# A change to a kernel

A Trainium2 kernel in Tile. Each change is traced through the code before it is run; then its result is given, and at the end why.

## The inputs

From the reference program:

~~~python
D_MODEL = 2048
BATCH = 1
SEQ = 256
DEPTH = 1
GRID_W = 64
D_MIX = D_MODEL
NH_A = 4
DH_A = D_MIX // 2 // NH_A
W_A = NH_A * DH_A
NH_B = 8
DH_B = (D_MIX - W_A) // NH_B
W_B = NH_B * DH_B
CHUNK = 64
WIN_ROWS_MAX = 8
WIN_COLS = 16
D_FF = ((8 * D_MODEL // 3 + 255) // 256) * 256
CONV_W = 3
N_MOD = 6
N_GATES = 4 * NH_A
IN_SIZES = (W_A, W_A, W_A, W_A, N_GATES, W_B, W_B, W_B)
IN_COLS = sum(IN_SIZES)
IN_SPLITS = tuple(int(s) for s in np.cumsum(IN_SIZES)[:-1])
EPS = 1e-6
DEPTH_2 = 2
N_MIXERS = 2
N_A = (DEPTH_2 + N_MIXERS - 1) // N_MIXERS
N_B = DEPTH_2 // N_MIXERS
NORM_EPS = 1e-6
SGU_BLOCK = 128
SGU_WIDTH = 2 * D_MODEL
SGU_GROUPS = 16
SGU_GROUP_DIM = SGU_WIDTH // SGU_GROUPS
MLA_HEADS = 16
Q_LORA_RANK = 448
KV_LORA_RANK = 512
QK_NOPE_DIM = 128
QK_ROPE_DIM = 64
V_HEAD_DIM = 128
MLA_WIDTH = MLA_HEADS * V_HEAD_DIM
ROPE_THETA = 10000.0
Q_BLOCK = 128
_drawn_inputs = setup_inputs
def setup_inputs(seed=0):
    out = dict(first_inputs(seed))
    for name, value in second_inputs(seed + 1).items():
        if name != "x":
            out[name + "_2"] = value
    return out
def setup_inputs(seed=0):
    import zlib
    import numpy as np
    out = dict(_drawn_inputs(seed))
    spreads = {}
    factors = {'g_norm1': 8.0,
     'g_head_a': 8.0,
     'rpb': 8.0,
     'g_norm2': 8.0,
     'conv_b': 8.0,
     'ada_b_2': 3.246,
     'post_g_2': 2.752,
     'sgu_norm_g_2': 6.012,
     'sgu_b_s_2': 5.077,
     'mla_q_norm_g_2': 8.0,
     'mla_kv_norm_g_2': 3.817}
    for name, (base, spread) in spreads.items():
        noise = np.random.default_rng([zlib.crc32(name.encode()), seed]).standard_normal(out[name].shape)
        drawn = base * np.exp(spread * noise) if base else spread * noise
        out[name] = __import__('jax').numpy.asarray(drawn.astype(out[name].dtype))
    for name, factor in factors.items():
        out[name] = (out[name] * factor).astype(out[name].dtype)
    return out
~~~

## The kernel

This version passes the check below. Parts that the changes do not touch are left out, as marked.

~~~python
from contextlib import ExitStack
import numpy as np
import concourse.bass as bass
import concourse.tile as tile
from concourse import mybir
from concourse._compat import with_exitstack
F32 = mybir.dt.float32
F32R = mybir.dt.float32r
AF = mybir.ActivationFunctionType
ALU = mybir.AluOpType
AX = mybir.AxisListType
PSUM = bass.MemoryType.PSUM
P = 128
S = 256
NB = 2
D = 2048
KD = D // P
DFF = 5632
KF = DFF // P
NCOL = 1024
KSUB = 2
PAIR = 2
EPS = 1e-6
EXP_SET = "natural_log_exp_and_others"
C_ID, C_UP, C_LO, C_WIN, C_COS, C_SIN, C_REV, C_ALL = 0, 128, 256, 384, 448, 512, 576, 704
def constants():
    c = np.zeros((P, C_ALL), np.float32)
    r = np.arange(P)
    c[:, C_ID:C_ID + P] = np.eye(P)
# ... lines 30 to 35 left out
    c[:, C_WIN:C_WIN + 64] = np.tile(np.where(inside, 0.0, 1e30), (2, 1))
# ... lines 37 to 43 left out
def net(ctx: ExitStack, tc: tile.TileContext, I, out: bass.AP, until=None):
    nc = tc.nc
    V, A, G, T, SY = nc.vector, nc.scalar, nc.gpsimd, nc.tensor, nc.sync
    def pool(name, bufs=1, stack=ctx, **kw):
        return stack.enter_context(tc.tile_pool(name=name, bufs=bufs, **kw))
    keep = pool("keep")
    wp = pool("wp")
    sm = pool("sm")
    ps = pool("ps", space=PSUM)
    def mm_bank():
        return ps.tile([P, 512], F32, tag="mm", name="mm", bufs=6)
    def ms_bank():
        return ps.tile([P, 512], F32, tag="ms", name="ms", bufs=2)
    def small(n, tag, bufs=4):
        return sm.tile([P, n], F32, tag=tag, name=tag, bufs=bufs)
    st_pool = [None]
    def stage8():
        return st_pool[0].tile([P, NB, NCOL], F32, tag="b8", name="b8", bufs=1)
    def scratch_hT():
        return keep.tile([P, 4, D], F32, tag="hT", name="scr")
    def w512(tag="w512", bufs=4):
        return sm.tile([P, 512], F32, tag=tag, name=tag, bufs=bufs)
    A.preload_act_table_set(EXP_SET)
    cst = keep.tile([P, C_ALL], F32, name="cst")
    vecT = keep.tile([P, 352 + 32], F32, name="vecT")
    x = keep.tile([P, NB, D], F32, name="x")
    ones = keep.tile([P, P], F32, name="ones")
    mhalf = keep.tile([P, 8], F32, name="mhalf")
    adaT = keep.tile([P, 12, KD], F32, name="adaT")
    cond = keep.tile([P, 2 * KD], F32, name="cond")
    mods = keep.tile([P, 5, KD], F32, name="mods")
    ident = cst[:, C_ID:C_ID + P]
    flip = cst[:, C_REV:C_REV + P]
    ones_r = keep.tile([P, P], F32R, name="ones_r")
    V.memset(ones, 1.0)
    V.tensor_copy(ones_r, ones)
    V.memset(mhalf, -0.5)
    rows = sm.tile([P, 4, P], F32, tag="w512", name="rows", bufs=4)
    G.memset(rows, 0.0)
    SY.dma_start(out=rows[0:16, 3, :], in_=I["c"].rearrange("o (k p) -> (o k) p", p=P))
    SY.dma_start(out=rows[16:32, 3, :], in_=I["c_2"].rearrange("o (k p) -> (o k) p", p=P))
    SY.dma_start(out=cst, in_=I["cst"])
    def fm(name, row0, blk, n, width=P, src=None):
        src = I[name] if src is None else src
        A.dma_start(out=rows[row0:row0 + n, blk, 0:width], in_=src)
    def load_vectors():
        flat = lambda n, p=P: I[n].rearrange("o (k p) -> (o k) p", p=p)
        fm("g_norm1", 0, 0, 16, src=flat("g_norm1"))
        fm("g_norm2", 16, 0, 16, src=flat("g_norm2"))
        fm("pre_g_2", 32, 0, 32, src=flat("pre_g_2"))
        fm("g_head_a", 64, 0, 8, src=flat("g_head_a"))
        fm("kv", 72, 0, 4, src=flat("mla_kv_norm_g_2"))
        fm("qn", 76, 0, 4, width=112, src=flat("mla_q_norm_g_2", 112))
        fm("bs", 80, 0, 16, src=I["sgu_b_s_2"][0])
        fm("gf", 96, 0, 16, src=I["g_final"].rearrange("(k p) -> k p", p=P))
        cw = I["conv_w"][0].rearrange("j (k p) -> (j k) p", p=P)
        fm("cw", 0, 1, 128, src=cw[0:128])
        fm("cw", 0, 2, 4, src=cw[128:132])
        fm("cb", 4, 2, 44, src=flat("conv_b"))
        fm("pg", 48, 2, 32, src=flat("post_g_2"))
        fm("ng", 80, 2, 32, src=flat("sgu_norm_g_2"))
    def transpose_vectors():
        pt = ms_bank()
        for b in range(3):
            n = (112, 128, 112)[b]
            T.transpose(pt[:, 112 * b + (16 if b == 2 else 0):][:, :n], rows[0:n, b, :], ident[0:n, 0:n])
        V.tensor_copy(vecT[:, 0:352], pt[:, 0:352])
    def vec(r0, n, blk=0):
        base = (0, 112, 240)[blk] + r0
        return vecT[:, base:base + n]
    load_vectors()
    pc = ms_bank()
    T.transpose(pc[:, 0:32], rows[0:32, 3, :], ident[0:32, 0:32])
    cT = small(32, "s32")
    V.tensor_copy(cT, pc[:, 0:32])
    e32 = small(32, "s32")
    A.activation(e32, cT, AF.Exp, scale=-1.0)
    V.tensor_scalar(out=e32, in0=e32, scalar1=1.0, scalar2=None, op0=ALU.add)
    V.reciprocal(e32, e32)
    V.tensor_mul(cond, cT, e32)
    def raw_tile():
        return wp.tile([P, KSUB * NCOL], F32, tag="raw", name="raw", bufs=4)
    ada_sets = [("w_ada", "b_ada", 0, j, 0) for j in range(6)] + [
        ("ada_w_2", "ada_b_2", l, j, 16) for l in range(2) for j in range(3)]
    def ada_unit(si, c0, width, new_raw):
        wn, bn, l, j, k0 = ada_sets[si]
        n0 = j * D + c0
        acc = wp.tile([P, NCOL], F32, tag="acc", name="acc", bufs=2)[:, 0:width]
        G.memset(acc, 0.0)
        SY.dma_start(out=acc[0:1, :], in_=I[bn][l:l + 1, n0:n0 + width])
        kpp = KSUB * NCOL // width
        for kp in range(KD // kpp):
            raw = new_raw().rearrange("p (k n) -> p k n", k=kpp)
            SY.dma_start(out=raw, in_=I[wn][l, kp * kpp * P:(kp + 1) * kpp * P, n0:n0 + width]
                         .rearrange("(k p) n -> p k n", p=P))
            for k in range(kpp):
                kb = kp * kpp + k
                V.scalar_tensor_tensor(out=acc, in0=raw[:, k, :], scalar=cond[:, k0 + kb:k0 + kb + 1], in1=acc,
                                       op0=ALU.mult, op1=ALU.add)
            if kp == KD // kpp - 1:
                pf = ms_bank()
                nb = width // P
                for b in range(nb):
                    T.matmul(pf[:, b:b + 1], lhsT=acc[:, b * P:(b + 1) * P], rhs=ones[:, 0:1], start=True, stop=True)
                V.tensor_copy(adaT[:, si, c0 // P:c0 // P + nb], pf[:, 0:nb])
            yield
    def ada_gen():
        for si in range(2, len(ada_sets)):
            for half in range(2):
                yield from ada_unit(si, half * NCOL, NCOL, raw_tile)
    ada = ada_gen()
    ada_state = {"done": 0, "credit": 0.0, "rate": 0.0, "head": None}
    def ada_step():
        try:
            next(ada)
            ada_state["done"] += 1
        except StopIteration:
            ada_state["rate"] = 0.0
    def ada_until(nsets):
        while ada_state["done"] < (nsets - 2) * 16:
            ada_step()
    def tick(amount):
        if ada_state["head"]:
            return ada_state["head"](amount)
        ada_state["credit"] += amount * ada_state["rate"]
        while ada_state["credit"] >= 1.0:
            ada_state["credit"] -= 1.0
            ada_step()
    def per_load(nn):
        return 4 if nn <= 512 else 2
    def products(ready, banks, nb, nk):
        for b in range(NB):
            bs = slice(b * P, (b + 1) * P)
            for k, pr, hi, lo, xh, xl in ready:
                for w, a, st, sp in ((hi, xh, k == 0, False), (lo, xh, False, False), (hi, xl, False, k == nk - 1)):
                    for c, bank in enumerate(banks[b]):
                        T.matmul(bank[:, 0:nb], lhsT=a[0:pr, bs], rhs=w[:, c * nb:(c + 1) * nb], start=st, stop=sp)
    def stream(W, ks, supers, lhs, evac, pre=None):
        gi = 0
        for groups in supers:
            banks = [[[mm_bank() for _ in range(nn // nb)] for _ in range(NB)] for _, nn, nb in groups]
            step = max(per_load(nn) for _, nn, _ in groups)
            for i0 in range(0, len(ks), step):
                if pre is not None:
                    pre(i0)
                for g, (n0, nn, nb) in enumerate(groups):
                    kpp = per_load(nn)
                    units, ready = 0, []
                    for i in range(i0, min(i0 + step, len(ks)), kpp):
                        m = min(kpp, len(ks) - i)
                        r0, pr = ks[i]
                        raw = raw_tile()
                        rv = raw[0:pr, 0:m * nn].rearrange("p (k n) -> p k n", k=m)
                        SY.dma_start(out=rv, in_=W[r0:r0 + m * pr, n0:n0 + nn].rearrange("(k p) n -> p k n", p=pr))
                        u = max(1, kpp // KSUB)
                        for k0 in range(0, m, u):
                            ku = min(u, m - k0)
                            hi = wp.tile([P, NCOL], F32R, tag="hi", name="hi", bufs=3)
                            lo = wp.tile([P, NCOL], F32R, tag="lo", name="lo", bufs=3)
                            src = raw[0:pr, k0 * nn:(k0 + ku) * nn]
                            A.copy(hi[0:pr, 0:ku * nn], src)
                            V.tensor_tensor(out=lo[0:pr, 0:ku * nn], in0=src, in1=hi[0:pr, 0:ku * nn].bitcast(F32),
                                            op=ALU.subtract)
                            for k in range(ku):
                                xh, xl = lhs(i + k0 + k, gi + g)
                                ready.append((i + k0 + k, pr, hi[0:pr, k * nn:(k + 1) * nn],
                                              lo[0:pr, k * nn:(k + 1) * nn], xh, xl))
                            units += 1
                            if units == PAIR or i + k0 + ku == min(i0 + step, len(ks)):
                                products(ready, banks[g], nb, len(ks))
                                units, ready = 0, []
                        tick(m * nn / (KSUB * NCOL))
            for g, (n0, nn, nb) in enumerate(groups):
                evac(gi, n0, banks[g])
                gi += 1
    def kblocks(rows_, p=P):
        return [(i * p, p) for i in range(rows_ // p)]
    def cgroups(c0, n, width=NCOL, nb=512):
        return [[(c0 + i * width, width, nb)] for i in range(n // width)]
    def cgroups_tail(c0, n):
        return cgroups(c0, n - NCOL) + cgroups(c0 + n - NCOL, NCOL, 512)
    def split_lhs(spool, srcT, order=None):
        have = {}
        def get(i, gi):
            if i % 2 == 0:
                kb = order[i] if order else i
                n = min(2, srcT.shape[1] - kb)
                h = spool.tile([P, 2, S], F32R, tag="sh", name="sh", bufs=3)
                l = spool.tile([P, 2, S], F32R, tag="sl", name="sl", bufs=3)
                A.copy(h[:, 0:n], srcT[:, kb:kb + n, :])
                V.tensor_tensor(out=l[:, 0:n], in0=srcT[:, kb:kb + n, :], in1=h[:, 0:n].bitcast(F32), op=ALU.subtract)
                have[0] = (h, l)
            h, l = have[0]
            return h[:, i % 2, :], l[:, i % 2, :]
        return get
    def row_bc(cols, dst):
        n = cols.shape[1]
        ch = sm.tile([P, 2, n], F32R, tag="ch", name="ch", bufs=2)
        V.tensor_copy(ch[:, 0], cols)
        V.tensor_tensor(out=ch[:, 1], in0=cols, in1=ch[:, 0].bitcast(F32), op=ALU.subtract)
        for c in range(0, n, 4):
            pt = ms_bank()
            for part in range(2):
                dg = sm.tile([P, 512], F32R, tag="w512", name="dg", bufs=4)
                V.tensor_tensor(out=dg.rearrange("p (a b) -> p a b", a=4),
                                in0=ident.unsqueeze(1).to_broadcast([P, 4, P]),
                                in1=ch[:, part, c:c + 4].bitcast(F32).unsqueeze(2).to_broadcast([P, 4, P]), op=ALU.mult)
                T.matmul(pt, lhsT=ones_r, rhs=dg, start=part == 0, stop=part == 1)
            A.copy(dst[:, c * P:(c + 4) * P], pt)
    def row_load(src, n0, n, dst):
        SY.dma_start(out=dst, in_=bass.AP(tensor=src.tensor, offset=n0, ap=[[0, P], [1, n]]))
    def rsqrt_mean(dst, sums, n, width):
        V.tensor_scalar(out=dst, in0=sums, scalar1=1.0 / n, scalar2=EPS, op0=ALU.mult, op1=ALU.add)
        G.tensor_tensor(out=dst, in0=dst, in1=mhalf[:, 0:width], op=ALU.pow)
    def ssq_acc(src, acc):
        j = w512("junk", 1)
        A.activation(j[:, 0:src.shape[-1]], src, AF.Square, accum_out=acc)
    def fold(parts):
        s = small(2, "s2")
        V.tensor_reduce(out=s, in_=parts, axis=AX.X, op=ALU.add)
        return s
    def to_hT(r, a, b, hh, hl, chunks=range(4), busy=False):
        for c in chunks:
            xs = sm.tile([P, NB, 512], F32, tag="xs", name="xs", bufs=2)
            for t in range(NB):
                V.tensor_scalar(out=xs[:, t], in0=x[:, t, c * 512:(c + 1) * 512], scalar1=r[:, t:t + 1], scalar2=None,
                                op0=ALU.mult)
            for k2 in range(2):
                pt = ms_bank()
                for k in range(2):
                    for t in range(NB):
                        T.transpose(pt[:, k * S + t * P:][:, :P], xs[:, t, (2 * k2 + k) * P:][:, :P], ident)
                kb = 4 * c + 2 * k2
                ht = w512()
                for k in range(2):
                    A.activation(ht[:, k * S:(k + 1) * S], pt[:, k * S:(k + 1) * S], AF.Identity,
                                 scale=a[:, kb + k:kb + k + 1], bias=b[:, kb + k:kb + k + 1])
                h3 = ht.rearrange("p (k s) -> p k s", k=2)
                (A.copy if busy else V.tensor_copy)(hh[:, kb:kb + 2, :], h3)
                V.tensor_tensor(out=hl[:, kb:kb + 2, :], in0=h3, in1=hh[:, kb:kb + 2, :].bitcast(F32), op=ALU.subtract)
    def new_hT():
        h = keep.tile([P, 2, KD, S], F32R, tag="hT", name="hT")
        return h[:, 0], h[:, 1]
    def scale_plus_one(dst, sc, g):
        V.scalar_tensor_tensor(out=dst, in0=sc, scalar=1.0, in1=g, op0=ALU.add, op1=ALU.mult)
    def evac_tm(banks, dst, nb=512, scale=None):
        for t in range(NB):
            for c, bk in enumerate(banks[t]):
                d = dst[:, t, c * nb:(c + 1) * nb]
                if scale is not None:
                    A.mul(d, bk[:, 0:nb], scale)
                elif c % 2:
                    V.tensor_copy(d, bk[:, 0:nb])
                else:
                    A.copy(d, bk[:, 0:nb])
    def transpose_pair(src, col, width=P, perm=None):
        pt = ms_bank()
        for k in range(2):
            for t in range(NB):
                T.transpose(pt[0:width, k * S + t * P:][:, :P], src[:, t, col + k * width:][:, :width], perm or ident)
        return pt
    def finish(t):
        with ExitStack():
            for b in range(NB):
                SY.dma_start(out=out[0, b * P:(b + 1) * P, :], in_=t[:, b, :])
    s0 = ctx.enter_context(ExitStack())
    head = pool("head", stack=s0)
    def head_raw():
        return head.tile([P, KSUB * NCOL], F32, tag="raw", name="raw", bufs=5)
    hh, hl = new_hT()
    r1 = small(2, "r1", 1)
    def load_x():
        for t in range(NB):
            SY.dma_start(out=x[:, t, :], in_=I["x"][0, t * P:(t + 1) * P, :])
        transpose_vectors()
        parts = small(8, "ssq")
        for t in range(NB):
            for c in range(4):
                ssq_acc(x[:, t, c * 512:(c + 1) * 512], parts[:, t * 4 + c:t * 4 + c + 1])
        rsqrt_mean(r1, fold(parts.rearrange("p (t c) -> p t c", t=NB)), D, 2)
    def head_gen():
        for q in range(4):
            for si in (1, 0):
                for _ in ada_unit(si, q * 512, 512, head_raw):
                    yield
            qs = slice(4 * q, 4 * q + 4)
            scale_plus_one(mods[:, 0, qs], adaT[:, 1, qs], vec(0, 16)[:, qs])
            to_hT(r1, mods[:, 0], adaT[:, 0], hh, hl, [q], busy=True)
            if q == 3:
                s0.close()
            yield
    head_steps = head_gen()
    head_state = {"n": 0, "credit": 0.0}
    def head_to(n):
        while head_state["n"] < n:
            next(head_steps)
            head_state["n"] += 1
    def head_part(i0):
        if i0 == 0:
            head_to(5)
            load_x()
        head_to(9 * (i0 // 4 + 1))
    def head_tick(amount):
        head_state["credit"] += 3.0 * amount
        n = min(int(head_state["credit"]), 36 - head_state["n"])
        head_state["credit"] -= n
        head_to(head_state["n"] + n)
    W = I["w_in"][0]
    s1 = ctx.enter_context(ExitStack())
    s2 = ExitStack()
    env = {}
    def open_stage_one():
        env["cat"] = pool("cat", stack=s1, reuse_waits="tile").tile([P, KD, S], F32, name="catT")
        env["f8"] = st_pool[0] = pool("f8", stack=s1.enter_context(s2), reuse_waits="tile")
    def fm_tile(name):
        if name not in env:
            env[name] = env["f8"].tile([P, 8, S], F32, tag="f8", name=name, bufs=4)
        return env[name]
    def tm_tile(name):
        return env["f8"].tile([P, NB, NCOL], F32, tag="f8", name=name, bufs=4)
    def lhs_h(i, gi):
        return hh[:, i, :], hl[:, i, :]
    def evac_fm(name, first=0, scale=None, perm=None):
        def go(gi, n0, banks):
            dstT = fm_tile(name)
            st = stage8()
            evac_tm(banks, st, scale=scale)
            for k in range(0, 4 * len(banks[0]), 2):
                pt = transpose_pair(st, k * P, perm=perm)
                (A.copy if k % 4 else V.tensor_copy)(dstT[:, first + k:first + k + 2, :].rearrange("p k s -> p (k s)"), pt)
        return go
    QB = dict(scale=-P ** -0.5, perm=flip)
    def evac_first(gi, n0, banks):
        if gi == 0:
            open_stage_one()
            evac_fm("kbT")(gi, n0, banks)
        else:
            evac_fm("qbT", 4, **QB)(gi, n0, banks)
    ada_state["head"] = head_tick
    stream(W, kblocks(D), [[(5136, NCOL, 512), (4624, 512, 512)]], lhs_h, evac_first, pre=head_part)
    ada_state.update(rate=0.81, head=None)
    bg = keep.tile([P, 16], F32, name="bg")
    gt = keep.tile([P, NB, 4, 4], F32, name="gt")
    SY.dma_start(out=bg, in_=bass.AP(tensor=I["b_gates"].tensor, offset=0, ap=[[0, P], [1, 16]]))
    def evac_gates(gi, n0, banks):
        for t in range(NB):
            V.tensor_tensor(out=gt[:, t].rearrange("p a b -> p (a b)"), in0=banks[t][0][:, 0:16], in1=bg, op=ALU.add)
        st = stage8()
        for t in range(NB):
            A.mul(st[:, t, 0:248], banks[t][0][:, 16:264], QB["scale"])
            A.mul(st[:, t, 248:512], banks[t][1][:, 0:264], QB["scale"])
        for k in range(0, 4, 2):
            pt = transpose_pair(st, k * P, perm=flip)
            (A.copy if k % 4 else V.tensor_copy)(fm_tile("qbT")[:, k:k + 2, :].rearrange("p k s -> p (k s)"), pt)
    stream(W, kblocks(D), [[(4096, 528, 264)]], lhs_h, evac_gates)
    kbT, qbT, catT = env["kbT"], env["qbT"], env["cat"]
    def gate_prep():
# ... lines 401 to 403 left out
        lf = keep.tile([P, 16], F32, name="lf")
        bc = keep.tile([P, 16], F32, name="bc")
        gs = keep.tile([P, 16], F32, name="gs")
        em = keep.tile([P, 16], F32, name="em")
        a = small(16, "s16")
        V.scalar_tensor_tensor(out=sh(a), in0=f, scalar=-1.0, in1=f, op0=ALU.mult, op1=ALU.max)
        A.activation(a, a, AF.Exp, scale=-1.0)
        A.activation(a, a, AF.Ln, bias=1.0)
        V.scalar_tensor_tensor(out=sh(lf), in0=f, scalar=0.0, in1=sh(a), op0=ALU.min, op1=ALU.subtract)
        up, lo = cst[:, C_UP:C_UP + P], cst[:, C_LO:C_LO + P]
# ... lines 414 to 422 left out
        V.tensor_tensor(out=sh(gs), in0=li, in1=sh(bc), op=ALU.subtract)
        pr = ms_bank()
# ... lines 425 to 427 left out
        ncm = keep.tile([4, 2, S], F32, name="ncm")
        pt = ms_bank()
        for d in range(2):
            cur = sm.tile([4, 2 * S], F32, tag="w512", name="scan", bufs=4)
# ... lines 432 to 435 left out
            while k < S:
                nxt = sm.tile([4, 2 * S], F32, tag="w512", name="scan", bufs=4)
# ... lines 438 to 445 left out
        V.tensor_tensor(out=em, in0=bc, in1=pt[:, 0:16], op=ALU.add)
        A.activation(em, em, AF.Exp, scale=-1.0)
        sel = keep.tile([4, 4, P], F32, name="sel")
# ... lines 449 to 454 left out
    for h in range(8):
        bt = sm.tile([P, 6, 64], F32, tag="w512", name="bt", bufs=4)
# ... lines 457 to 460 left out
        V.tensor_tensor(out=bt, in0=cst[:, C_WIN:C_WIN + 64].unsqueeze(1).to_broadcast([P, 6, 64]), in1=bt,
                        op=ALU.subtract)
# ... lines 463 to 494 left out
    hs = keep.tile([P, 4, NB], F32, name="hs")
    rh = keep.tile([P, 4, NB], F32, name="rh")
    for h in range(4):
        nbc = ms_bank()
        for d in range(2):
            T.matmul(nbc[:, d * S:(d + 1) * S], lhsT=sel[:, h, :], rhs=ncm[:, d, :], start=True, stop=True)
        sT = ms_bank()
        for s in range(NB):
            for k in range(2):
                T.matmul(sT[:, s * S:(s + 1) * S], lhsT=kaT[:, 2 * h + k, s * P:(s + 1) * P], rhs=qaT[:, 2 * h + k, :],
                         start=k == 0, stop=k == 1)
        pm = {}
        for d in range(2):
            for s in range(NB):
                full = d == s
                t0, tn = (0, S) if full else (s * P, P)
                e = sm.tile([P, S], F32, tag="w256", name="e", bufs=4)
                gcol = (s * 2 + d) * 4 + h
                V.tensor_scalar(out=e[:, 0:tn], in0=nbc[:, d * S + t0:d * S + t0 + tn], scalar1=gs[:, gcol:gcol + 1],
                                scalar2=0.0, op0=ALU.add, op1=ALU.min)
                A.activation(e[:, 0:tn], e[:, 0:tn], AF.Exp)
                dg = e[:, s * P - t0:s * P - t0 + P]
                sign = 1 if d == 0 else -1
                G.affine_select(out=dg, in_=dg, pattern=[[sign, P]], compare_op=ALU.is_ge, fill=0.0, base=0,
                                channel_multiplier=-sign)
                p_ = sm.tile([P, S], F32, tag="pm", name="pm", bufs=4)
# ... lines 521 to 525 left out
        num = sm.tile([P, NB, 2, 256], F32, tag="xs", name="num", bufs=2)
        den = small(4, "den").rearrange("p (t d) -> p t d", t=NB)
        pd = ms_bank()
        for t in range(NB):
            for d in range(2):
# ... lines 531 to 543 left out
        q = sm.tile([P, NB, 2], F32, tag="q4", name="q4", bufs=2)
        V.scalar_tensor_tensor(out=q, in0=den, scalar=-1.0, in1=den, op0=ALU.mult, op1=ALU.max)
        V.tensor_tensor(out=q, in0=q, in1=em.rearrange("p (t d h) -> p t d h", t=NB, d=2)[:, :, :, h], op=ALU.max)
# ... lines 547 to 571 left out
    if until == "cat":
        with tc.tile_pool(name="dbg", bufs=1) as dbg:
# ... lines 574 to 590 left out
    def flat8(t):
        return t.rearrange("p t n -> p (t n)")
    def reordered(W_, order):
        return [(kb * P, P) for kb in order]
    order = list(range(8, 16)) + list(range(8))
    parts = small(8, "ssq")
    with ExitStack() as s3:
# ... lines 598 to 600 left out
        W = I["w_out"][0]
        def gates_ready(gi, n0, banks):
            if gi == 0:
                ada_until(3)
                row_bc(adaT[:, 2], gate)
            residual(gate, parts)(gi, n0, banks)
        stream(W, reordered(W, order), cgroups_tail(0, D), get, gates_ready)
    s1.close()
    if until == "x1":
        return finish(x)
    ada_until(5)
    ada_state["rate"] = 0.4
    r2 = small(2, "s2")
    rsqrt_mean(r2, fold(parts.rearrange("p (t c) -> p t c", t=NB)), D, 2)
    scale_plus_one(mods[:, 1], adaT[:, 4], vec(16, 16))
    hh, hl = new_hT()
    to_hT(r2, mods[:, 1], adaT[:, 3], hh, hl)
    s1 = ctx.enter_context(ExitStack())
    glu_p = pool("glu", stack=s1)
    glu = glu_p.tile([P, KF, S], F32, name="glu")
    s2 = s1.enter_context(ExitStack())
    st_pool[0] = pool("st2", stack=s2)
    cwT = vecT[:, 112:112 + 132]
    cbT = vecT[:, 112 + 132:112 + 176]
    def evac_g(gi, n0, banks):
        nch = len(banks[0])
        st = stage8()
        evac_tm(banks, st)
        for k in range(0, 4 * nch, 2):
            fb = (n0 - DFF) // P + k
            pt = transpose_pair(st, k * P)
            t1 = w512()
            for j in range(2):
                f = fb + j
# ... lines 635 to 641 left out
    def evac_u(gi, n0, banks):
        nch = len(banks[0])
        st = stage8()
        evac_tm(banks, st)
        for k in range(0, 4 * nch, 2):
            fb = n0 // P + k
            pt = transpose_pair(st, k * P)
            gl = glu[:, fb:fb + 2, :].rearrange("p k s -> p (k s)")
            V.tensor_tensor(out=gl, in0=gl, in1=pt, op=ALU.mult)
    W = I["w_up"][0]
# ... lines 652 to 662 left out
    with ExitStack() as s3:
# ... lines 664 to 668 left out
        def evac_down(gi, n0, banks):
            if gi == 0:
                ada_until(6)
                row_bc(adaT[:, 5], gate)
            residual(gate, parts, parts2, gfin)(gi, n0, banks)
        stream(I["w_down"][0], kblocks(DFF), cgroups_tail(0, D), get, evac_down)
# ... lines 675 to 677 left out
    m1 = small(2, "s2")
    V.tensor_scalar(out=m1, in0=s1_, scalar1=1.0 / D, scalar2=EPS, op0=ALU.mult, op1=ALU.add)
    r3 = small(2, "r3", 1)
    V.tensor_scalar(out=r3, in0=s2_, scalar1=1.0 / D, scalar2=None, op0=ALU.mult)
    V.scalar_tensor_tensor(out=r3, in0=m1, scalar=EPS, in1=r3, op0=ALU.mult, op1=ALU.add)
    G.tensor_tensor(out=r3, in0=r3, in1=mhalf[:, 0:2], op=ALU.pow)
    rf = keep.tile([P, 2], F32, name="rf")
    G.tensor_tensor(out=rf, in0=m1, in1=mhalf[:, 0:2], op=ALU.pow)
    ada_until(8)
    scale_plus_one(mods[:, 2], adaT[:, 7], vec(32, 16))
    hh, hl = new_hT()
    to_hT(r3, mods[:, 2], adaT[:, 6], hh, hl)
    for t in range(NB):
        V.tensor_scalar(out=x[:, t, :], in0=x[:, t, :], scalar1=rf[:, t:t + 1], scalar2=None, op0=ALU.mult)
    if until == "x2":
        return finish(x)
    SW = 4096
    s1 = ctx.enter_context(ExitStack())
    sg = pool("sg", stack=s1)
    v = sg.tile([P, NB, SW], F32, name="v")
    wsT = sg.tile([P, 16, P], F32, name="wsT")
    stats = sg.tile([P, NB, 8, 6], F32, name="stats")
    s2 = s1.enter_context(ExitStack())
    st_pool[0] = pool("st3", stack=s2)
    ws = stage8().rearrange("p t n -> p (t n)").rearrange("p (g s) -> p g s", g=16)
    SY.dma_start(out=ws, in_=I["sgu_w_s_2"][0].rearrange("g t s -> t g s"))
    V.memset(ws[0:64, :, 64:128], 0.0)
    for g in range(0, 16, 4):
        pt = ms_bank()
        for j in range(4):
            T.transpose(pt[:, j * P:(j + 1) * P], ws[:, g + j, :], ident)
        A.copy(wsT[:, g:g + 4, :].rearrange("p g t -> p (g t)"), pt)
    def evac_v(gi, n0, banks):
        for t in range(NB):
            for c in range(2):
                n = n0 - SW + c * 512
                A.activation(v[:, t, n:n + 512], banks[t][c], AF.Gelu)
                V.bn_stats(out=stats[:, t, n // 512, :], in_=v[:, t, n:n + 512])
    W = I["sgu_w_in_2"][0]
    stream(W, kblocks(D), cgroups(SW, SW), lhs_h, evac_v)
    mv = small(4, "mv", 1).rearrange("p (t m) -> p t m", t=NB)
    vr = small(4, "vr")
    for t in range(NB):
        V.bn_aggr(out=mv[:, t, :], in_=stats[:, t])
    V.tensor_scalar(out=vr[:, 0:2], in0=mv[:, :, 1], scalar1=EPS, scalar2=None, op0=ALU.add)
    G.tensor_tensor(out=vr[:, 0:2], in0=vr[:, 0:2], in1=mhalf[:, 0:2], op=ALU.pow)
    V.scalar_tensor_tensor(out=vr[:, 2:4], in0=mv[:, :, 0], scalar=-1.0, in1=vr[:, 0:2], op0=ALU.mult, op1=ALU.mult)
    bsT = vec(80, 16)
    for hf in range(2):
        ng = flat8(stage8())
        row_load(I["sgu_norm_g_2"], hf * D, D, ng)
        for t in range(NB):
            for c in range(4):
                n = hf * D + c * 512
                vc = v[:, t, n:n + 512]
                V.tensor_scalar(out=vc, in0=vc, scalar1=vr[:, t:t + 1], scalar2=vr[:, 2 + t:3 + t], op0=ALU.mult,
                                op1=ALU.add)
                V.tensor_tensor(out=vc, in0=vc, in1=ng[:, c * 512:(c + 1) * 512], op=ALU.mult)
                pt = ms_bank()
                for j in range(2):
                    T.matmul(pt[:, j * 256:(j + 1) * 256], lhsT=wsT[:, n // 256 + j, :], rhs=vc[:, j * 256:(j + 1) * 256],
                             start=True, stop=True)
                for j in range(2):
                    A.activation(vc[:, j * 256:(j + 1) * 256], pt[:, j * 256:(j + 1) * 256], AF.Identity,
                                 bias=bsT[:, n // 256 + j:n // 256 + j + 1])
    def evac_mul(func, c0):
        def go(gi, n0, banks):
            for t in range(NB):
                for c in range(2):
                    n = n0 - c0 + c * 512
                    o = w512()
                    A.activation(o, banks[t][c], func)
                    V.tensor_tensor(out=v[:, t, n:n + 512], in0=v[:, t, n:n + 512], in1=o, op=ALU.mult)
        return go
# ... lines 752 to 754 left out
    yT = keep.tile([P, 32, S], F32, tag="hT", name="yT")
    for k in range(0, 32, 2):
        pt = transpose_pair(v, k * P)
        (A.copy if k % 4 else V.tensor_copy)(yT[:, k:k + 2, :].rearrange("p k s -> p (k s)"), pt)
    if until == "sgu":
        SY.dma_start(out=out[0, 0:P, :], in_=v[:, 0, 0:D])
        SY.dma_start(out=out[0, P:S, :], in_=v[:, 1, D:])
        return
    def post_residual(yb, gp, gsrc, psrc, nsets):
        sums = small(8, "ssq")
        def go(gi, n0, banks):
            if gi == 0:
                ada_until(nsets)
                gm = small(16, "gm", 2)
                V.tensor_tensor(out=gm, in0=gsrc, in1=psrc, op=ALU.mult)
                row_bc(gm, gp)
            for t in range(NB):
                for c, bk in enumerate(banks[t]):
                    n = n0 + c * 512
                    ssq_acc(bk, sums[:, t * 4 + n // 512:t * 4 + n // 512 + 1])
                    V.tensor_tensor(out=yb[:, t, n:n + 512], in0=bk, in1=gp[:, n:n + 512], op=ALU.mult)
        def end(sums_x):
            ry = small(2, "s2")
            rsqrt_mean(ry, fold(sums.rearrange("p (t c) -> p t c", t=NB)), D, 2)
            for t in range(NB):
                for c in range(4):
                    xc = x[:, t, c * 512:(c + 1) * 512]
                    V.scalar_tensor_tensor(out=xc, in0=yb[:, t, c * 512:(c + 1) * 512], scalar=ry[:, t:t + 1], in1=xc,
                                           op0=ALU.mult, op1=ALU.add)
                    if sums_x is not None:
                        ssq_acc(xc, sums_x[:, t * 4 + c:t * 4 + c + 1])
                    else:
                        SY.dma_start(out=out[0, t * P:(t + 1) * P, c * 512:(c + 1) * 512], in_=xc)
        return go, end
    parts = small(8, "ssq")
    with ExitStack() as s3:
        sp = pool("sp3", stack=s3, reuse_waits="tile")
        get = split_lhs(sp, yT)
        gp = v[:, 0, D:2 * D]
        yb = v[:, :, 0:D]
        go, end = post_residual(yb, gp, adaT[:, 8], vec(48, 16, 2), 9)
        stream(I["sgu_w_out_2"][0], kblocks(SW), cgroups_tail(0, D), get, go)
        end(parts)
    s1.close()
    if until == "x3":
        return finish(x)
    r4 = small(2, "s2")
    rsqrt_mean(r4, fold(parts.rearrange("p (t c) -> p t c", t=NB)), D, 2)
    ada_until(11)
    scale_plus_one(mods[:, 3], adaT[:, 10], vec(48, 16))
    hh, hl = new_hT()
    to_hT(r4, mods[:, 3], adaT[:, 9], hh, hl)
    s1 = ctx.enter_context(ExitStack())
    ml = pool("ml", stack=s1)
    s2 = s1.enter_context(ExitStack())
    st_pool[0] = pool("st4", stack=s2)
    oT = ml.tile([P, 16, S], F32, name="oT")
    krT = ml.tile([P, 2, S], F32, name="krT")
    mk = ml.tile([P, S], F32, name="mk")
    V.memset(mk, 0.0)
    V.memset(mk[0:64, 192:256], 1e30)
    V.memset(krT, 0.0)
    cos = cst[:, C_COS:C_COS + 64].rearrange("p (b i) -> p b i", b=NB)
    sin = cst[:, C_SIN:C_SIN + 64].rearrange("p (b i) -> p b i", b=NB)
    def rope(dst, src):
        n = src.shape[2]
        cb = cos.unsqueeze(2).to_broadcast([P, NB, n, 32])
        sb = sin.unsqueeze(2).to_broadcast([P, NB, n, 32])
        a, b = src[:, :, :, 0:32], src[:, :, :, 32:64]
        for half, (f0, f1, op) in enumerate(((cb, sb, ALU.subtract), (sb, cb, ALU.add))):
            tmp = ml.tile([P, NB, 4, 32], F32, tag="rope", name="rope", bufs=2)
            tn, d = tmp[:, :, 0:n, :], dst[:, :, :, half * 32:(half + 1) * 32]
            V.tensor_tensor(out=d, in0=a, in1=f0, op=ALU.mult)
            V.tensor_tensor(out=tn, in0=b, in1=f1, op=ALU.mult)
            V.tensor_tensor(out=d, in0=d, in1=tn, op=op)
    cqhl = ml.tile([P, 2, 4, S], F32R, name="cqhl")
    ckhl = ml.tile([P, 2, 4, S], F32R, name="ckhl")
    def evac_lat(gi, n0, banks):
        st = stage8()
        evac_tm(banks, st)
        s4 = small(4, "s4")
        for t in range(NB):
            ssq_acc(st[:, t, 0:448], s4[:, t:t + 1])
            ssq_acc(st[:, t, 448:960], s4[:, 2 + t:3 + t])
        r = small(4, "s4")
        V.tensor_scalar(out=r[:, 0:2], in0=s4[:, 0:2], scalar1=1.0 / 448, scalar2=EPS, op0=ALU.mult, op1=ALU.add)
        V.tensor_scalar(out=r[:, 2:4], in0=s4[:, 2:4], scalar1=1.0 / 512, scalar2=EPS, op0=ALU.mult, op1=ALU.add)
        G.tensor_tensor(out=r, in0=r, in1=mhalf[:, 0:4], op=ALU.pow)
        kr2 = ml.tile([P, NB, P], F32, tag="kr2", name="kr2", bufs=1)
        for t in range(NB):
            V.tensor_scalar(out=st[:, t, 0:448], in0=st[:, t, 0:448], scalar1=r[:, t:t + 1], scalar2=None, op0=ALU.mult)
            V.tensor_scalar(out=st[:, t, 448:960], in0=st[:, t, 448:960], scalar1=r[:, 2 + t:3 + t], scalar2=None,
                            op0=ALU.mult)
        rope(kr2[:, :, 0:64].unsqueeze(2), st[:, :, 960:1024].unsqueeze(2))
        V.tensor_copy(kr2[:, :, 64:P], kr2[:, :, 0:64])
        for hl_, col, w, g0 in ((cqhl, 0, 112, 76), (ckhl, 448, P, 72)):
            for k in range(0, 4, 2):
                pt = transpose_pair(st, col + k * w, w)
                f = w512()
                for j in range(2):
                    A.mul(f[0:w, j * S:(j + 1) * S], pt[0:w, j * S:(j + 1) * S], vec(g0 + k + j, 1)[0:w])
                f3 = f.rearrange("p (k s) -> p k s", k=2)[0:w]
                V.tensor_copy(hl_[0:w, 0, k:k + 2, :], f3)
                V.tensor_tensor(out=hl_[0:w, 1, k:k + 2, :], in0=f3, in1=hl_[0:w, 0, k:k + 2, :].bitcast(F32),
                                op=ALU.subtract)
        pt = ms_bank()
        for t in range(NB):
            T.transpose(pt[:, t * P:(t + 1) * P], kr2[:, t, :], ident)
        for j in range(2):
            V.tensor_copy(krT[j * 64:(j + 1) * 64, j, :], pt[j * 64:(j + 1) * 64, 0:S])
    def evac_z(gi, n0, banks):
        st = stage8()
        for t in range(NB):
            for c in range(2):
                A.activation(st[:, t, c * 512:(c + 1) * 512], banks[t][c], AF.Silu)
        for k in range(0, 8, 2):
            pt = transpose_pair(st, k * P)
            kb = (n0 - 1024) // P + k
            (A.copy if k % 4 else V.tensor_copy)(oT[:, kb:kb + 2, :].rearrange("p k s -> p (k s)"), pt)
    W = I["mla_w_in_2"][0]
    stream(W, kblocks(D), [[(0, NCOL, 512)]], lhs_h, evac_lat)
    stream(W, kblocks(D), cgroups(1024, D), lhs_h, evac_z)
    def lhs_of(hl_):
        return lambda i, gi: (hl_[:, 0, i, :], hl_[:, 1, i, :])
    QS = float(192 ** -0.5)
    A.preload_act_table_set(EXP_SET)
    hscr = keep.tile([P, 2, 4096], F32, tag="hT", name="hscr")
    for hg in range(4):
# ... lines 883 to 887 left out
        def evac_q(gi, n0, banks):
# ... lines 889 to 893 left out
            qr = ml.tile([P, NB, 4, 64], F32, tag="qr", name="qr", bufs=1)
# ... lines 895 to 907 left out
        def evac_kv(gi, n0, banks):
            st = sm.tile([P, NB, 4, P], F32, tag="xs", name="kst", bufs=2)
# ... lines 910 to 952 left out
        SY.dma_start(out=out[0, 0:P, :], in_=oT[:, 0:8, :].rearrange("p k s -> p (k s)"))
        SY.dma_start(out=out[0, P:S, :], in_=oT[:, 8:16, :].rearrange("p k s -> p (k s)"))
# ... lines 955 to 965 left out
_INS = ["x", "c", "w_ada", "b_ada", "g_norm1", "w_in", "b_gates", "g_head_a", "rpb", "w_out", "g_norm2", "w_up",
# ... lines 967 to 969 left out
def kernel(**inputs):
# ... lines 971 to 974 left out
    for name in _INS + ["cst"]:
        a = constants() if name == "cst" else np.ascontiguousarray(inputs[name])
        arrays[f"in_{name}_dram"] = a
        args[name] = nc.dram_tensor(f"in_{name}_dram", a.shape, mybir.dt.from_np(a.dtype), kind="ExternalInput").ap()
    o = nc.dram_tensor("out_0_dram", (1, S, D), F32, kind="ExternalOutput").ap()
# ... lines 980 to 984 left out
~~~

## The check

Each version is built for the chip and then run in the instruction-level simulator with its race detector on. The run must end, and the outputs must be finite and agree with the reference within bounds. A version can fail by a data race, a semaphore race, a deadlock, NaN or inf, wrong values, a read of memory that it has not written, or a refusal by the build. The simulator fills memory that was never written with NaN and refuses most reads of bytes that still belong to an earlier tile. Tile gives a tile its slot at its first write; tiles of one tag take their slots in the order in which the code first writes them, while other ready work may be reordered; a deadlock over slots is found when the kernel is built. The race detector takes semaphore waits and drains, with what follows from them, as order. Queue order serves between TensorE's matmuls and transposes, except in the row-tile case below; on another engine it does not order a compute instruction's write after an earlier compute instruction's read, whatever the distance. It also counts as data races, when nothing orders them, two engines on one PSUM bank and 32-partition quadrant, reads included; two matmuls from different row tiles of one tiling mode into one bank and quadrant; and two Pool instructions in which different Q7 cores both read or both write the same 16 partitions, the cores being counted from each operand's start partition. A wait on an engine's compute instruction covers its earlier compute instructions. Most reads of SBUF or PSUM bytes last written under another tensor's name are refused, padding included.

## Change 1, to the kernel above

~~~diff
--- before.py
+++ after.py
@@ -1,4 +1,4 @@
-from contextlib import ExitStack
+from contextlib import ExitStack, nullcontext
 import numpy as np
 import concourse.bass as bass
 import concourse.tile as tile
@@ -20,6 +20,7 @@
 NCOL = 1024
 KSUB = 2
 PAIR = 2
+SKIP = 4
 EPS = 1e-6
 EXP_SET = "natural_log_exp_and_others"
 C_ID, C_UP, C_LO, C_WIN, C_COS, C_SIN, C_REV, C_ALL = 0, 128, 256, 384, 448, 512, 576, 704
@@ -70,6 +71,7 @@
     ones = keep.tile([P, P], F32, name="ones")
     mhalf = keep.tile([P, 8], F32, name="mhalf")
     adaT = keep.tile([P, 12, KD], F32, name="adaT")
+    biasT = keep.tile([P, 12, KD], F32, name="biasT")
     cond = keep.tile([P, 2 * KD], F32, name="cond")
     mods = keep.tile([P, 5, KD], F32, name="mods")
     ident = cst[:, C_ID:C_ID + P]
@@ -80,6 +82,7 @@
     V.memset(mhalf, -0.5)
     rows = sm.tile([P, 4, P], F32, tag="w512", name="rows", bufs=4)
     G.memset(rows, 0.0)
+    brows = sm.tile([96, 2, P], F32, tag="w512", name="brows", bufs=4)
     SY.dma_start(out=rows[0:16, 3, :], in_=I["c"].rearrange("o (k p) -> (o k) p", p=P))
     SY.dma_start(out=rows[16:32, 3, :], in_=I["c_2"].rearrange("o (k p) -> (o k) p", p=P))
     SY.dma_start(out=cst, in_=I["cst"])
@@ -87,6 +90,8 @@
         src = I[name] if src is None else src
         A.dma_start(out=rows[row0:row0 + n, blk, 0:width], in_=src)
     def load_vectors():
+        A.dma_start(out=brows[:, 0, :], in_=I["b_ada"].rearrange("o (k p) -> (o k) p", p=P))
+        A.dma_start(out=brows[:, 1, :], in_=I["ada_b_2"].rearrange("o (k p) -> (o k) p", p=P))
         flat = lambda n, p=P: I[n].rearrange("o (k p) -> (o k) p", p=p)
         fm("g_norm1", 0, 0, 16, src=flat("g_norm1"))
         fm("g_norm2", 16, 0, 16, src=flat("g_norm2"))
@@ -102,6 +107,11 @@
         fm("cb", 4, 2, 44, src=flat("conv_b"))
         fm("pg", 48, 2, 32, src=flat("post_g_2"))
         fm("ng", 80, 2, 32, src=flat("sgu_norm_g_2"))
+    def transpose_biases():
+        pt = ms_bank()
+        for j in range(2):
+            T.transpose(pt[:, j * 96:(j + 1) * 96], brows[:, j, :], ident[0:96, 0:96])
+        V.tensor_copy(biasT.rearrange("p s k -> p (s k)"), pt[:, 0:192])
     def transpose_vectors():
         pt = ms_bank()
         for b in range(3):
@@ -123,14 +133,11 @@
     V.tensor_mul(cond, cT, e32)
     def raw_tile():
         return wp.tile([P, KSUB * NCOL], F32, tag="raw", name="raw", bufs=4)
-    ada_sets = [("w_ada", "b_ada", 0, j, 0) for j in range(6)] + [
-        ("ada_w_2", "ada_b_2", l, j, 16) for l in range(2) for j in range(3)]
+    ada_sets = [("w_ada", 0, j, 0) for j in range(6)] + [("ada_w_2", l, j, 16) for l in range(2) for j in range(3)]
     def ada_unit(si, c0, width, new_raw):
-        wn, bn, l, j, k0 = ada_sets[si]
+        wn, l, j, k0 = ada_sets[si]
         n0 = j * D + c0
         acc = wp.tile([P, NCOL], F32, tag="acc", name="acc", bufs=2)[:, 0:width]
-        G.memset(acc, 0.0)
-        SY.dma_start(out=acc[0:1, :], in_=I[bn][l:l + 1, n0:n0 + width])
         kpp = KSUB * NCOL // width
         for kp in range(KD // kpp):
             raw = new_raw().rearrange("p (k n) -> p k n", k=kpp)
@@ -138,14 +145,18 @@
                          .rearrange("(k p) n -> p k n", p=P))
             for k in range(kpp):
                 kb = kp * kpp + k
-                V.scalar_tensor_tensor(out=acc, in0=raw[:, k, :], scalar=cond[:, k0 + kb:k0 + kb + 1], in1=acc,
-                                       op0=ALU.mult, op1=ALU.add)
+                cs = cond[:, k0 + kb:k0 + kb + 1]
+                if kb == 0:
+                    V.tensor_scalar(out=acc, in0=raw[:, k, :], scalar1=cs, scalar2=None, op0=ALU.mult)
+                else:
+                    V.scalar_tensor_tensor(out=acc, in0=raw[:, k, :], scalar=cs, in1=acc, op0=ALU.mult, op1=ALU.add)
             if kp == KD // kpp - 1:
                 pf = ms_bank()
                 nb = width // P
                 for b in range(nb):
                     T.matmul(pf[:, b:b + 1], lhsT=acc[:, b * P:(b + 1) * P], rhs=ones[:, 0:1], start=True, stop=True)
-                V.tensor_copy(adaT[:, si, c0 // P:c0 // P + nb], pf[:, 0:nb])
+                V.tensor_tensor(out=adaT[:, si, c0 // P:c0 // P + nb], in0=pf[:, 0:nb],
+                                in1=biasT[:, si, c0 // P:c0 // P + nb], op=ALU.add)
             yield
     def ada_gen():
         for si in range(2, len(ada_sets)):
@@ -162,13 +173,28 @@
     def ada_until(nsets):
         while ada_state["done"] < (nsets - 2) * 16:
             ada_step()
+    def stage(total, rate):
+        ada_state.update(total=total, at=0.0, rate=rate, head=None)
     def tick(amount):
         if ada_state["head"]:
             return ada_state["head"](amount)
+        ada_state["at"] += amount
         ada_state["credit"] += amount * ada_state["rate"]
+        if ada_state["at"] < 3.0 or ada_state["at"] > ada_state["total"] - 2.0:
+            return
         while ada_state["credit"] >= 1.0:
             ada_state["credit"] -= 1.0
             ada_step()
+    def after_norm():
+        if last_xs:
+            last_xs[1] -= 1
+            if last_xs[1] == 0:
+                ins = last_xs[0]
+                last_xs.clear()
+                return nullcontext()
+            if last_xs[1] < 3:
+                return tc.issue_after(last_xs[0].ins)
+        return nullcontext()
     def per_load(nn):
         return 4 if nn <= 512 else 2
     def products(ready, banks, nb, nk):
@@ -202,8 +228,9 @@
                             lo = wp.tile([P, NCOL], F32R, tag="lo", name="lo", bufs=3)
                             src = raw[0:pr, k0 * nn:(k0 + ku) * nn]
                             A.copy(hi[0:pr, 0:ku * nn], src)
-                            V.tensor_tensor(out=lo[0:pr, 0:ku * nn], in0=src, in1=hi[0:pr, 0:ku * nn].bitcast(F32),
-                                            op=ALU.subtract)
+                            with after_norm():
+                                V.tensor_tensor(out=lo[0:pr, 0:ku * nn], in0=src, in1=hi[0:pr, 0:ku * nn].bitcast(F32),
+                                                op=ALU.subtract)
                             for k in range(ku):
                                 xh, xl = lhs(i + k0 + k, gi + g)
                                 ready.append((i + k0 + k, pr, hi[0:pr, k * nn:(k + 1) * nn],
@@ -262,12 +289,15 @@
         s = small(2, "s2")
         V.tensor_reduce(out=s, in_=parts, axis=AX.X, op=ALU.add)
         return s
+    last_xs = []
     def to_hT(r, a, b, hh, hl, chunks=range(4), busy=False):
         for c in chunks:
             xs = sm.tile([P, NB, 512], F32, tag="xs", name="xs", bufs=2)
             for t in range(NB):
-                V.tensor_scalar(out=xs[:, t], in0=x[:, t, c * 512:(c + 1) * 512], scalar1=r[:, t:t + 1], scalar2=None,
-                                op0=ALU.mult)
+                ins = V.tensor_scalar(out=xs[:, t], in0=x[:, t, c * 512:(c + 1) * 512], scalar1=r[:, t:t + 1],
+                                      scalar2=None, op0=ALU.mult)
+            if c == 0:
+                last_xs[:] = [ins, SKIP]
             for k2 in range(2):
                 pt = ms_bank()
                 for k in range(2):
@@ -340,6 +370,7 @@
             head_state["n"] += 1
     def head_part(i0):
         if i0 == 0:
+            transpose_biases()
             head_to(5)
             load_x()
         head_to(9 * (i0 // 4 + 1))
@@ -381,7 +412,7 @@
             evac_fm("qbT", 4, **QB)(gi, n0, banks)
     ada_state["head"] = head_tick
     stream(W, kblocks(D), [[(5136, NCOL, 512), (4624, 512, 512)]], lhs_h, evac_first, pre=head_part)
-    ada_state.update(rate=0.81, head=None)
+    stage(60, 0.83)
     bg = keep.tile([P, 16], F32, name="bg")
     gt = keep.tile([P, NB, 4, 4], F32, name="gt")
     SY.dma_start(out=bg, in_=bass.AP(tensor=I["b_gates"].tensor, offset=0, ap=[[0, P], [1, 16]]))
@@ -508,7 +539,7 @@
             for s in range(NB):
                 full = d == s
                 t0, tn = (0, S) if full else (s * P, P)
-                e = sm.tile([P, S], F32, tag="w256", name="e", bufs=4)
+                e = sm.tile([P, S], F32, tag="w256", name="e", bufs=3)
                 gcol = (s * 2 + d) * 4 + h
                 V.tensor_scalar(out=e[:, 0:tn], in0=nbc[:, d * S + t0:d * S + t0 + tn], scalar1=gs[:, gcol:gcol + 1],
                                 scalar2=0.0, op0=ALU.add, op1=ALU.min)
@@ -609,7 +640,7 @@
     if until == "x1":
         return finish(x)
     ada_until(5)
-    ada_state["rate"] = 0.4
+    stage(132, 0.4)
     r2 = small(2, "s2")
     rsqrt_mean(r2, fold(parts.rearrange("p (t c) -> p t c", t=NB)), D, 2)
     scale_plus_one(mods[:, 1], adaT[:, 4], vec(16, 16))
@@ -684,6 +715,7 @@
     rf = keep.tile([P, 2], F32, name="rf")
     G.tensor_tensor(out=rf, in0=m1, in1=mhalf[:, 0:2], op=ALU.pow)
     ada_until(8)
+    stage(128, 0.4)
     scale_plus_one(mods[:, 2], adaT[:, 7], vec(32, 16))
     hh, hl = new_hT()
     to_hT(r3, mods[:, 2], adaT[:, 6], hh, hl)
@@ -699,20 +731,23 @@
     stats = sg.tile([P, NB, 8, 6], F32, name="stats")
     s2 = s1.enter_context(ExitStack())
     st_pool[0] = pool("st3", stack=s2)
-    ws = stage8().rearrange("p t n -> p (t n)").rearrange("p (g s) -> p g s", g=16)
-    SY.dma_start(out=ws, in_=I["sgu_w_s_2"][0].rearrange("g t s -> t g s"))
-    V.memset(ws[0:64, :, 64:128], 0.0)
-    for g in range(0, 16, 4):
-        pt = ms_bank()
-        for j in range(4):
-            T.transpose(pt[:, j * P:(j + 1) * P], ws[:, g + j, :], ident)
-        A.copy(wsT[:, g:g + 4, :].rearrange("p g t -> p (g t)"), pt)
+    def spatial_weights():
+        ws = stage8().rearrange("p t n -> p (t n)").rearrange("p (g s) -> p g s", g=16)
+        SY.dma_start(out=ws, in_=I["sgu_w_s_2"][0].rearrange("g t s -> t g s"))
+        G.memset(ws[0:64, :, 64:128], 0.0)
+        for g in range(0, 16, 4):
+            pt = ms_bank()
+            for j in range(4):
+                T.transpose(pt[:, j * P:(j + 1) * P], ws[:, g + j, :], ident)
+            A.copy(wsT[:, g:g + 4, :].rearrange("p g t -> p (g t)"), pt)
     def evac_v(gi, n0, banks):
         for t in range(NB):
             for c in range(2):
                 n = n0 - SW + c * 512
                 A.activation(v[:, t, n:n + 512], banks[t][c], AF.Gelu)
                 V.bn_stats(out=stats[:, t, n // 512, :], in_=v[:, t, n:n + 512])
+        if gi == 0:
+            spatial_weights()
     W = I["sgu_w_in_2"][0]
     stream(W, kblocks(D), cgroups(SW, SW), lhs_h, evac_v)
     mv = small(4, "mv", 1).rearrange("p (t m) -> p t m", t=NB)
@@ -801,6 +836,7 @@
     r4 = small(2, "s2")
     rsqrt_mean(r4, fold(parts.rearrange("p (t c) -> p t c", t=NB)), D, 2)
     ada_until(11)
+    stage(50, 0.6)
     scale_plus_one(mods[:, 3], adaT[:, 10], vec(48, 16))
     hh, hl = new_hT()
     to_hT(r4, mods[:, 3], adaT[:, 9], hh, hl)
@@ -811,9 +847,6 @@
     oT = ml.tile([P, 16, S], F32, name="oT")
     krT = ml.tile([P, 2, S], F32, name="krT")
     mk = ml.tile([P, S], F32, name="mk")
-    V.memset(mk, 0.0)
-    V.memset(mk[0:64, 192:256], 1e30)
-    V.memset(krT, 0.0)
     cos = cst[:, C_COS:C_COS + 64].rearrange("p (b i) -> p b i", b=NB)
     sin = cst[:, C_SIN:C_SIN + 64].rearrange("p (b i) -> p b i", b=NB)
     def rope(dst, src):
@@ -830,6 +863,9 @@
     cqhl = ml.tile([P, 2, 4, S], F32R, name="cqhl")
     ckhl = ml.tile([P, 2, 4, S], F32R, name="ckhl")
     def evac_lat(gi, n0, banks):
+        G.memset(mk, 0.0)
+        G.memset(mk[0:64, 192:256], 1e30)
+        G.memset(krT, 0.0)
         st = stage8()
         evac_tm(banks, st)
         s4 = small(4, "s4")
~~~

### Trace

1. The hunks in order.
 - Import of `nullcontext`; `SKIP = 4`.
 - `biasT` [P, 12, 16] in `keep`.
 - `brows` [96, 2, P] on tag `w512`, with two Activation-queue DMAs into it.
 - `transpose_biases`: one `ms` bank, two transposes, one copy.
 - `ada_sets` loses its bias name. `ada_unit` loses the memset and bias DMA, begins with `tensor_scalar`, and ends with an add of `biasT`.
 - `stage` and `tick` gain `total` and `at`.
 - `after_norm` wraps the `lo` subtract; `last_xs` is set in `to_hT`.
 - `head_part` calls `transpose_biases`.
 - `stage(60, 0.83)`, `stage(132, 0.4)`, `stage(128, 0.4)` and `stage(50, 0.6)`.
 - Tag `w256` goes from 4 to 3 slots.
 - `spatial_weights` moves into `evac_v`, with its memset on Pool.
 - The memsets of `mk` and `krT` move into `evac_lat`, on Pool.

2. Bias layout. `b_ada` is (1, 12288) and becomes 96 rows of 128. `ada_b_2` is (2, 6144) and becomes 48 rows per layer, 96 in all. Transpose j puts row r at column 96j + r. `biasT` flattens (s, k) as 16s + k. For si = 1, block k, the row is 16 + k, the old `n0 = j*D + c0` over 128. For si = 10 (l = 1, j = 1) the row is 48 + 16 + k = 64 + k in the second half, column 160 + k = 16·10 + k. With c0 = 1024, `c0 // P` = 8 gives columns 8..15 of that set. Every index agrees.

3. Are all bytes of `brows` and `biasT` written before they are read? The two DMAs fill [96, 0, 128] and [96, 1, 128], the whole tile. `pt[:, 0:192]` is covered by 0..95 and 96..191 over 128 partitions, since each output has 128 rows. The copy fills all 192 columns. The operands start at partition 0 and both transposes come from TensorE, so one bank serves them. `ident` comes from the `cst` DMA, as for the `c` transpose.

4. First read of `biasT`: does an `ada_unit` finish earlier? `head_to` is reached only through `head_part` and `head_tick`. `pre(0)` runs first in `stream` and calls `transpose_biases()` before `head_to(5)`. Width 512 gives kpp = 4, four yields per unit, so step 4 closes si = 1 and reads `biasT[:, 1, 0:4]` after the copy. Closed by that call order.

5. Slots of `w512`. `rows` is written first, `brows` second, leaving two of four. `brows` is released by its transposes at `head_part(0)`; `rows` by `transpose_vectors` in `load_x`. Between them `ada_unit` uses no `w512`. `to_hT` with `ht = w512()` comes after both. No tile waits on a later one. A slot is 2048 bytes; `brows` needs 2·128·4 = 1024.

6. `ada_unit` without the memset. At kb = 0, `tensor_scalar` writes `acc` over `width`, from `raw[:, 0, :]` of the same width. kb = 1 through 15 add. The matmuls read blocks inside `width`, so the other half at width 512 is never read. Previously row 0 began with the bias and the ones-matmul summed it in; now it is added once after the sum, so the result agrees within rounding. The last add has one PSUM input `pf` and one SBUF input on VectorE, where the Trainium skill (PSUM page) allows at most one PSUM tensor input. `pf[:, 0:nb]` is written by nb matmuls, all columns. Reuse of the two `acc` slots waits on earlier matmuls, which depend on nothing later.

7. `tick`: could a missing key or an endless loop arise? During the first stream `head` is set and returns before `at` is touched; `stage` then sets `at` and `total`. Each trip of the credit loop subtracts 1, also once the generator is exhausted. `ada_until` needs `done` of (nsets - 2)·16; each set gives 2 halves × 8 yields = 16, ten sets give 160, enough even for nsets = 12. The gate only delays steps; `ada_until(3)`, 5, 6, 8, 9 and 11 still stand before the printed reads of `adaT`. A burst after `at` reaches 3.0 takes raw tiles in program order, between finished stream loads.

8. `after_norm`. `last_xs` is a closure name bound before any `stream` call. After `to_hT` with c = 0 it holds [ins, 4]. `lo` 1: 3, plain. `lo` 2: 2, an edge. `lo` 3: 1, an edge. `lo` 4: 0, cleared. At `list.clear` the value `ins` has been taken already and goes unused. In later calls c = 1..3 do not touch it. Each edge runs from an earlier VectorE instruction to a later one.

9. Can that edge close a cycle over slots? Suppose `hi` copies run ahead and fill three `hi` slots while `lo` 2 waits for the xs normalisation. That instruction needs `x`, `r` and an `xs` slot. These depend on earlier `ada` raws, on `parts`, and on earlier readers of `xs`, none of which needs a later `hi`, `lo` or raw. In the head, chunk 0 is traced in `head_to(9)` before the first `lo`, and its raws come from the `head` pool. All added edges point forward in program order, and the normalisation that they start from needs no later tile, so no cycle forms. They carry no synchronisation and remove no wait.

10. `w256` at 3. Each of four (d, s) trips writes one `e`: add/min, Exp, `affine_select`. The lines that consume `e` (521 to 525) are left out; the separate `pm` tile with four slots is what printed code shows outliving the trip. Nothing printed keeps four `e` tiles live. Space: `biasT` adds 768 bytes and `w256` drops 1024, a small decrease.

11. `spatial_weights`. `cgroups(4096, 4096)` gives gi = 0..3, so it runs once. `st_pool[0]` is `st3` then. The DMA writes all of `ws`, Pool zeroes [0:64, 16, 64:128] in SBUF, four groups of transposes read, and `wsT` is filled entirely. Its first reader is the `hf` loop after the stream. `ng` takes the single `b8` slot next and waits for the transposes. The four `ms` banks wanted cycle through two, each released by its `A.copy`. The DMA-to-memset order comes from the dependency on one tile.

12. `evac_lat`. The stream has one group, so it runs once. `mk` and `krT` are first written there, whole, before `V.tensor_copy(krT[...])` at the end of the same function. The attention readers come after this stream. Do different Pool cores meet on `mk`? Both memsets start at partition 0, so partition block 16k belongs to core k in both; the skill's GPSIMD page gives each core its own 16 partitions and warns only of other cores. The same-tile overlap of `mk[0:64, 192:256]` is also a tracked dependency. Pool touches no PSUM in any new line.

13. Forecast weighing. No certain fault was found. The riskiest additions are the `issue_after` edges around `lo`, which step 9 closes, and the three-slot `w256`, whose consumer lines are left out. The new bias read is closed by `transpose_biases()` standing before `head_to(5)`. A pass is expected.

Verdict before the run: it passes the check (chance of passing: 87 in 100).

### Result

The version passed the check.

## Why change 1 passed

A near version read memory that it had not written, or went out of bounds:

~~~text
RuntimeError: Attempt to read data for sbuf tensor biasT_74 (id: 12) accessed memory that's uninitialized
~~~

From that version to this one:

~~~diff
--- before.py
+++ after.py
@@ -344,5 +344,4 @@
     r1 = small(2, "r1", 1)
     def load_x():
-        transpose_biases()
         for t in range(NB):
             SY.dma_start(out=x[:, t, :], in_=I["x"][0, t * P:(t + 1) * P, :])
@@ -372,4 +371,5 @@
     def head_part(i0):
         if i0 == 0:
+            transpose_biases()
             head_to(5)
             load_x()
~~~

The easiest place to break was the first read of `biasT`. The old `ada_unit` put its bias into `acc` by DMA; the new one ends in a `V.tensor_tensor` that reads `biasT[:, si, c0 // P:c0 // P + nb]`, so `biasT` must be filled by an instruction issued earlier.

In `head_part`, with `i0 == 0`, `transpose_biases()` stands before `head_to(5)`. A unit of width 512 has kpp = 4 and four yields, so the first four steps complete the unit for si = 1 and read `biasT[:, 1, 0:4]` within `head_to(5)`. The copy of `pt[:, 0:192]` has by then been issued for all 12 · 16 = 192 columns.

In the near version `transpose_biases()` was the first line of `load_x`, which runs after `head_to(5)`. The read in step four therefore preceded the only write, and the simulator reported that a read of `biasT_74` "accessed memory that's uninitialized". The dependency tracking can order a reader only after a writer already issued in the code; no wait could have brought the later write forward. The rule comes from the message and the order of the code.

On a chip. No chip run of this version is shown, and a pass in the simulator leaves that open.

The trace in hindsight. Step 4 decided it: it counts four yields per unit and names the read of `biasT[:, 1, 0:4]` inside `head_to(5)`, the very read that fails in the near version.

Step 8 holds: "At `list.clear` the value `ins` has been taken already and goes unused" is true, and "`lo` 1: 3, plain" is true because the test is `last_xs[1] < 3`; the counts 3, 2, 1, 0 recount correctly. 

Step 10 rested on the left-out lines that consume `e`. The pass settles that doubt for three `w256` slots in the build, and also the doubt in step 9 about a cycle through the `issue_after` edges.

To carry over. When a per-unit load is replaced by one shared tile filled by a helper, count the generator steps run before that helper is called, and check that none of them reaches the first read of the tile.
